# A change to a kernel

A Trainium2 kernel in Tile for eight cores. Each change is traced through the code before it is run; then its result is given, and at the end why.

## The inputs

From the reference program:

~~~python
D_MODEL = 2048
BATCH = 1
SEQ = 256
DEPTH = 1
CHUNK = 64
Q_BLOCK = 128
EPS = 1e-6
MIX_WIDTH = D_MODEL
N_GROUPS = 4
GROUP_WIDTH = MIX_WIDTH // N_GROUPS
CONV_WIDTH = 3
POOL_WINDOWS = (2, 4, 8, 16)
POOL_GROUP_DIM = GROUP_WIDTH // len(POOL_WINDOWS)
GLA_HEADS = 4
GLA_VALUE_DIM = GROUP_WIDTH // GLA_HEADS
GLA_KEY_DIM = GLA_VALUE_DIM // 2
GLA_RANK = 16
GLA_TAU = 16.0
FOX_HEADS = 4
FOX_HEAD_DIM = GROUP_WIDTH // FOX_HEADS
FOX_GATE_BIAS = 3.0
D_FF = -(-8 * D_MODEL // (3 * 256)) * 256
IN_SPLITS = (
    GROUP_WIDTH, GROUP_WIDTH, GROUP_WIDTH,
    GROUP_WIDTH,
    GLA_HEADS * GLA_KEY_DIM, GLA_HEADS * GLA_KEY_DIM, GROUP_WIDTH, GROUP_WIDTH, GLA_RANK,
    GROUP_WIDTH, GROUP_WIDTH, GROUP_WIDTH, FOX_HEADS,
)
IN_COLS = sum(IN_SPLITS)
kernel_name = 'hybrid_conv_pool_gla_fox_trunk'
_first_inputs = setup_float32
_narrow_inputs = setup_float32
~~~

The reference program's inputs, by name, type and shape, before any split over the cores:

~~~text
x: bfloat16 [1, 256, 2048]
norm_mix_g: bfloat16 [1, 2048]
w_in: bfloat16 [1, 2048, 5140]
conv_w: bfloat16 [1, 3, 1, 512]
pool_w: bfloat16 [1, 4, 128, 128]
pool_scale: bfloat16 [1, 512]
gla_w_decay: bfloat16 [1, 16, 256]
gla_b_decay: bfloat16 [1, 256]
gla_out_g: bfloat16 [1, 128]
fox_q_g: bfloat16 [1, 128]
fox_k_g: bfloat16 [1, 128]
fox_b_f: bfloat16 [1, 4]
w_out: bfloat16 [1, 2048, 2048]
norm_ffn_g: bfloat16 [1, 2048]
w_gate: bfloat16 [1, 2048, 5632]
w_up: bfloat16 [1, 2048, 5632]
w_down: bfloat16 [1, 5632, 2048]
~~~

## The kernel

This version passes the check below.

~~~python
import contextlib
import numpy as np
import ml_dtypes
from concourse import bass, mybir
BF = mybir.dt.bfloat16
F32 = mybir.dt.float32
U8 = mybir.dt.uint8
AF = mybir.ActivationFunctionType
OP = mybir.AluOpType
AX = mybir.AxisListType
EPS = 1e-6
ALL = ("core_a", "core_b", "hbm")
O_CB, O_CC, O_CH, O_PU = 0, 512, 1024, 1536
O_GQ, O_GK, O_GV, O_GG, O_GA = 2048, 2304, 2560, 3072, 3584
O_FQ, O_FK, O_FV, O_FF = 3600, 4112, 4624, 5136
def input_shard_spec():
    return {
        "w_out": (None, None, ALL),
        "w_gate": (None, None, ALL),
        "w_up": (None, None, ALL),
        "w_down": (None, None, ALL),
        "norm_ffn_g": (None, ALL),
    }
def _consts():
    t = np.arange(128)
    ident = np.eye(128, dtype=np.float32)
    tri = (t[:, None] <= t[None, :]).astype(np.float32)
    causal = np.where(t[None, :] <= t[:, None], 0.0, -1e30).astype(np.float32)
    cf = np.concatenate([ident, tri, causal], axis=1)
    band = np.zeros((128, 4, 384), np.float32)
    T = np.arange(256)
    for g, w in enumerate((2, 4, 8, 16)):
        full = ((T[:, None] <= T[None, :]) & (T[:, None] > T[None, :] - w)).astype(np.float32)
        full = full / np.minimum(T + 1, w)[None, :].astype(np.float32) - np.eye(256, dtype=np.float32)
        band[:, g, 0:256] = full[0:128, :]
        band[:, g, 256:384] = full[128:256, 128:256]
    ml = np.zeros((128, 384), np.uint8)
    mu = np.zeros((128, 256), np.uint8)
    S = np.arange(256)
    full_l = S[:, None] <= S[None, :]
    full_u = (S[:, None] > S[None, :]) & (S[:, None] // 64 == S[None, :] // 64)
    ml[:, 0:256] = full_l[0:128, :]
    ml[:, 256:384] = full_l[128:256, 128:256]
    mu[:, 0:128] = full_u[0:128, 0:128]
    mu[:, 128:256] = full_u[128:256, 128:256]
    return (
        cf,
        ident.astype(ml_dtypes.bfloat16),
        band.reshape(128, 4 * 384).astype(ml_dtypes.bfloat16),
        np.concatenate([ml, mu], axis=1),
    )
def kernel(tc, ins, outs):
    with tc.manual_schedule():
        _body(tc, ins, outs)
def _body(tc, ins, outs):
    nc = tc.nc
    out = outs[0]
    V, A, G, T, S = nc.vector, nc.scalar, nc.gpsimd, nc.tensor, nc.sync
    groups = [list(range(8))]
    pid = nc.partition_id()
    role = pid % 4
    pr = pid // 4
    cf_np, ib_np, band_np, msk_np = _consts()
    cf_d = nc.inline_tensor(cf_np, name="cf")
    ib_d = nc.inline_tensor(ib_np, name="ib")
    band_d = nc.inline_tensor(band_np, name="band")
    msk_d = nc.inline_tensor(msk_np, name="msk")
    SYNC = mybir.DependencyInfo(mybir.DependencyClass.Sync, mybir.DependencyReason.DATA)
    x = ins["x"][0]
    win = ins["w_in"][0].rearrange("(kt p) n -> p kt n", p=128)
    with contextlib.ExitStack() as es:
        P = es.enter_context(tc.tile_pool(name="sb", bufs=1))
        FT = es.enter_context(tc.tile_pool(name="ft", bufs=1))
        PS = es.enter_context(tc.tile_pool(name="ps", bufs=1, space=bass.MemoryType.PSUM))
        def mmt():
            return PS.tile([128, 512], F32, name="mm", tag="mm", bufs=6)
        def tpt(dt=BF):
            return PS.tile([128, 1024] if dt == BF else [128, 512], dt, name="tp", tag="tp", bufs=2)
        xs = P.tile([128, 16, 256], BF, name="xs")
        xg = P.tile([128, 16, 256], BF, name="xg")
        ysl = [P.tile([128, 2, 128], BF, name=f"ysl{b}") for b in range(2)]
        yall = [P.tile([128, 8, 256], BF, name=f"yall{b}") for b in range(2)]
        wo = P.tile([128, 16, 256], BF, name="wo")
        wgu = P.tile([128, 16, 1408], BF, name="wgu")
        wr = P.tile([128, 12288], BF, name="wr")
        wd = wr[:, 0:10240].rearrange("p (r t n) -> p r t n", r=8, t=5)
        wdt = wr[:, 10240:12288].rearrange("p (r n) -> p r n", r=8)
        xown = P.tile([128, 2, 256], BF, name="xown")
        gmix = P.tile([16, 128], BF, name="gmix")
        gm = P.tile([128, 16], F32, name="gm")
        gffn = P.tile([128, 2], BF, name="gffn")
        cf = P.tile([128, 384], F32, name="cf")
        identf, trif, causal = cf[:, 0:128], cf[:, 128:256], cf[:, 256:384]
        identb = P.tile([128, 128], BF, name="identb")
        t3 = P.tile([128, 384], BF, name="t3")
        cmask = P.tile([128, 384], F32, name="cmask")
        onesb = P.tile([128, 128], BF, name="onesb")
        onesf = P.tile([128, 128], F32, name="onesf")
        epst = P.tile([128, 1], F32, name="epst")
        rtok = P.tile([128, 2], F32, name="rtok")
        rb = P.tile([128, 256], F32, name="rb")
        rd = P.tile([128, 2, 128], F32, name="rd")
        junk = P.tile([128, 128], F32, name="junk")
        warm = P.tile([128, 512], BF, name="warm")
        wq_ = wr[:, 0:4096].rearrange("p (k n) -> p k n", k=16)
        wk_ = wr[:, 4096:8192].rearrange("p (k n) -> p k n", k=16)
        wv_ = wr[:, 8192:12288].rearrange("p (k n) -> p k n", k=16)
        w4_ = wgu[:, :, 448:704]
        w0 = P.tile([128, 16, 16], BF, name="w0")
        par = P.tile([128, 12], BF, name="par")
        bf_ = P.tile([128, 4], BF, name="bf_")
        wdec = P.tile([16, 128], BF, name="wdec")
        msk = P.tile([128, 640], U8, name="msk")
        bt = P.tile([128, 2, 384], BF, name="bt")
        pw = P.tile([128, 2, 128], BF, name="pw")
        bdec, og, qg, cw, psc = par[:, 0:1], par[:, 1:2], par[:, 2:4], par[:, 4:10].rearrange("p (a j) -> p a j", a=2), par[:, 10:12]
        A.dma_start(out=identb[:], in_=ib_d[:, :])
        for c in range(2):
            S.dma_start_transpose(out=xs[:, 8 * c : 8 * c + 8, :], in_=x[:, 1024 * c : 1024 * (c + 1)])
        b0, b1, b3 = role % 2, role // 2, role // 3
        def sel(r0, r1, r2, r3):
            e = b0 * (r1 - r0) + b1 * (r2 - r0) + b3 * (r3 - r2 - r1 + r0) + r0
            return e
        half = sel(128, 256, 256, 256)
        def wl(dst, base, n, mid=lambda: None):
            off = S.snap(base + pr * half).with_bounds(min_val=0, max_val=5140 - n)
            for a, b in ((0, 8), (8, 16)):
                S.dma_start(out=dst[:, a:b, :], in_=win[:, a:b, bass.ds(off, n)])
                if a == 0:
                    mid()
        wl(
            wq_,
            sel(O_GQ, O_CC, O_PU, O_FQ),
            256,
            lambda: S.dma_start(out=w0[:], in_=win[:, :, bass.ds(S.snap(sel(O_GA, 5124, 5124, 5124)).with_bounds(min_val=0, max_val=5124), 16)]),
        )
        wl(wk_, sel(O_GK, O_CH, O_PU, O_FK), 256)
        vb = S.snap(sel(O_GV, O_CB, O_PU, O_FV) + pr * 256).with_bounds(min_val=0, max_val=4884)
        for a, b in ((0, 8), (8, 16)):
            S.dma_start(out=wv_[:, a:b, :], in_=win[:, a:b, bass.ds(vb, 256)])
        G.memset(warm[:], 0.0)
        G.dma_start(out=gmix[:], in_=ins["norm_mix_g"][0].rearrange("(k p) -> k p", p=128))
        G.dma_start(out=cf[:], in_=cf_d[:, :])
        G.memset(onesf[:], 1.0)
        G.memset(epst[:], EPS)
        G.memset(onesb[:], 1.0)
        G.memset(t3[:, 256:384], 1.0)
        G.memset(cmask[:, 128:256], 0.0)
        G.dma_start(out=bdec, in_=ins["gla_b_decay"][0][bass.ds(pr * 128, 128)].unsqueeze(1))
        G.dma_start(out=wdec[:], in_=ins["gla_w_decay"][0][:, bass.ds(pr * 128, 128)])
        G.dma_start(out=qg[:, 0:1], in_=ins["fox_q_g"][0].unsqueeze(1))
        G.dma_start(out=bf_[:], in_=ins["fox_b_f"][0].partition_broadcast(128))
        G.dma_start(out=qg[:, 1:2], in_=ins["fox_k_g"][0].unsqueeze(1))
        G.dma_start(out=msk[:], in_=msk_d[:, :])
        G.dma_start(out=og, in_=ins["gla_out_g"][0].unsqueeze(1))
        for i in range(2):
            G.tensor_copy(t3[:, 128 * i : 128 * i + 128], trif)
            G.tensor_copy(cmask[:, 256 * i : 256 * i + 128], causal)
        def heat(n, w=512, pw_=None):
            pw_ = mmt() if pw_ is None else pw_
            for _ in range(n):
                T.matmul(pw_[:, 0:w], lhsT=warm[:, 0:128], rhs=warm[:, 0:w], start=True, stop=True)
        def rsq(o, i, scale, tmp):
            A.activation(tmp, i, AF.Ln, bias=epst[0 : tmp.shape[0]], scale=scale)
            A.activation(o, tmp, AF.Exp, scale=-0.5)
        sst = P.tile([128, 2], F32, name="sst")
        tln = P.tile([128, 2], F32, name="tln")
        def prep_rd():
            for b in range(2):
                V.tensor_scalar(rd[:, b, :], identf, rtok[:, b : b + 1], None, OP.mult)
        def prep_rb():
            pb = tpt(F32)
            for b in range(2):
                T.matmul(pb[:, 128 * b : 128 * b + 128], lhsT=onesf[:], rhs=rd[:, b, :], start=True, stop=True)
            V.tensor_copy(rb[:], pb[:, 0:256])
        def prep():
            A.preload_act_table_set("natural_log_exp_and_others")
            gps = tpt()
            T.transpose(gps[:, 0:16], gmix[:], identb[0:16, 0:16])
            V.tensor_copy(gm[:], gps[:, 0:16])
            pgr = [mmt(), mmt()]
            for kt in range(16):
                if kt == 8:
                    heat(1)
                for b in range(2):
                    xb = xs[:, kt, 128 * b : 128 * b + 128]
                    T.matmul(pgr[b][:, 0:128], lhsT=xb, rhs=xb, start=(kt == 0), stop=(kt == 15))
                if kt % 3 == 2:
                    A.activation(xg[:, kt, :], xs[:, kt, :], AF.Copy, scale=gm[:, kt : kt + 1])
                else:
                    V.tensor_scalar(xg[:, kt, :], xs[:, kt, :], gm[:, kt : kt + 1], None, OP.mult)
            heat(3)
            for b in range(2):
                V.scalar_tensor_tensor(junk[:], pgr[b][:, 0:128], 1.0, identf, OP.mult, OP.mult, accum_out=sst[:, b : b + 1])
            rsq(rtok[:], sst[:], 1.0 / 2048, tln[:])
        rb2 = rb[:].unsqueeze(1).broadcast_to([128, 2, 256])
        def v2(ps):
            return ps[:].rearrange("p (a t) -> p a t", a=2)
        def zT(ps, off, w, c0, n):
            for kt in range(16):
                T.matmul(ps[0:n, off : off + 256], lhsT=w[:, kt, c0 : c0 + n], rhs=xg[:, kt, :], start=(kt == 0), stop=(kt == 15))
        def zN(ps, off, w, n, b):
            for kt in range(16):
                T.matmul(ps[:, off : off + n], lhsT=xg[:, kt, 128 * b : 128 * b + 128], rhs=w[:, kt, 0:n], start=(kt == 0), stop=(kt == 15))
        def mm_k(ps, w, j, k0, k1):
            for kt in range(k0, k1):
                T.matmul(ps[:, 0:256], lhsT=w[:, kt, 128 * j : 128 * j + 128], rhs=xg[:, kt, :], start=(kt == 0), stop=(kt == 15))
        def gla(p, W):
            sc = W.tile([128, 2, 384], BF, name="sc")
            V.memset(sc[:], 0.0)
            S.dma_start(out=w4_[:, 0:8, :], in_=win[:, 0:8, bass.ds(p * 256 + O_GG, 256)])
            S.dma_start(out=w4_[:, 8:16, :], in_=win[:, 8:16, bass.ds(p * 256 + O_GG, 256)])
            prep()
            wa, wq, wk, wg, wv = w0, wq_, wk_, w4_, wv_
            bdf = W.tile([128, 1], F32, name="bdf")
            pq = mmt()
            mm_k(pq, wq, 0, 0, 8)
            pa = mmt()
            for b in range(2):
                zN(pa, 16 * b, wa, 16, b)
            an = W.tile([128, 2, 16], BF, name="an")
            for b in range(2):
                V.tensor_scalar(an[:, b, :], pa[:, 16 * b : 16 * b + 16], rtok[:, b : b + 1], None, OP.mult)
            prep_rd()
            V.tensor_copy(bdf[:], bdec)
            pat = tpt()
            for b in range(2):
                T.transpose(pat[0:16, 128 * b : 128 * b + 128], an[:, b, :], identb[:])
            aT = W.tile([16, 256], BF, name="aT")
            V.tensor_copy(aT[:], pat[0:16, 0:256])
            prep_rb()
            pl = mmt()
            T.matmul(pl[:, 0:256], lhsT=wdec[:], rhs=aT[:], start=True, stop=True)
            mm_k(pq, wq, 0, 8, 16)
            pk = mmt()
            mm_k(pk, wk, 0, 0, 16)
            ab = W.tile([128, 256], F32, name="ab")
            A.activation(ab[:], pl[:, 0:256], AF.Abs, bias=bdf[:])
            A.activation(ab[:], ab[:], AF.Exp, scale=-1.0)
            A.activation(ab[:], ab[:], AF.Ln, bias=onesf[:, 0:1])
            la = W.tile([128, 256], F32, name="la")
            V.tensor_scalar(la[:], pl[:, 0:256], bdf[:], 0.0, OP.add, OP.min)
            V.tensor_tensor(la[:], la[:], ab[:], OP.subtract)
            C = W.tile([128, 256], F32, name="C")
            V.tensor_tensor_scan(C[:], onesf[:, 0:1].broadcast_to([128, 256]), la[:], 0.0, OP.mult, OP.add)
            C4 = C[:].rearrange("p (n t) -> p n t", n=4)
            D = W.tile([128, 256], F32, name="D")
            D4 = D[:].rearrange("p (n t) -> p n t", n=4)
            V.tensor_tensor(D4, C4, C4[:, :, 31:32].broadcast_to([128, 4, 64]), OP.subtract)
            V.tensor_scalar(D[:], D[:], 1360.0, -1360.0, OP.min, OP.max)
            mid = W.tile([128, 4], F32, name="mid")
            V.tensor_scalar(mid[:].unsqueeze(2), C4[:, :, 31:32], 1.0 / 16, None, OP.mult)
            Ep = W.tile([128, 256], BF, name="Ep")
            En = W.tile([128, 256], BF, name="En")
            EX = W.tile([128, 4, 128], BF, name="EX")
            A.activation(EX[:, 0, 0:64], C[:, 0:64], AF.Exp, scale=-1.0 / 16, bias=mid[:, 1:2])
            A.activation(EX[:, 1, :], C[:, 0:128], AF.Exp, scale=-1.0 / 16, bias=mid[:, 2:3])
            A.activation(EX[:, 2, :], C[:, 0:128], AF.Exp, scale=-1.0 / 16, bias=mid[:, 3:4])
            A.activation(EX[:, 3, 0:64], C[:, 128:192], AF.Exp, scale=-1.0 / 16, bias=mid[:, 3:4])
            A.activation(En[:], D[:], AF.Exp, scale=-1.0 / 16)
            A.activation(Ep[:], D[:], AF.Exp, scale=1.0 / 16)
            qT = W.tile([128, 256], BF, name="qT")
            kT = W.tile([128, 256], BF, name="kT")
            V.scalar_tensor_tensor(qT[:], pq[:, 0:256], 0.125, rb[:], OP.mult, OP.mult)
            V.tensor_copy(EX[:, 0, 64:128], En[:, 64:128])
            V.tensor_copy(EX[:, 3, 64:128], En[:, 192:256])
            V.tensor_tensor(kT[:], pk[:, 0:256], rb[:], OP.mult)
            QL = W.tile([128, 256], BF, name="QL")
            QU = W.tile([128, 256], BF, name="QU")
            KL = W.tile([128, 256], BF, name="KL")
            KU = W.tile([128, 256], BF, name="KU")
            KX = W.tile([128, 4, 128], BF, name="KX")
            V.tensor_tensor(QL[:], qT[:], Ep[:], OP.mult)
            V.tensor_tensor(KL[:], kT[:], En[:], OP.mult)
            V.tensor_tensor(KX[:, 0:3, :], EX[:, 0:3, :], kT[:, 0:128].unsqueeze(1).broadcast_to([128, 3, 128]), OP.mult)
            V.tensor_tensor(KX[:, 3, :], EX[:, 3, :], kT[:, 128:256], OP.mult)
            V.tensor_tensor(QU[:], qT[:], En[:], OP.mult)
            V.tensor_tensor(KU[:], kT[:], Ep[:], OP.mult)
            vt = W.tile([128, 2, 256], BF, name="vt")
            pv = [mmt(), mmt()]
            def vm(b, k0, k1):
                for kt in range(k0, k1):
                    T.matmul(pv[b][:, 0:256], lhsT=xg[:, kt, 128 * b : 128 * b + 128], rhs=wv[:, kt, :], start=(kt == 0), stop=(kt == 15))
            vm(0, 0, 8)
            vm(1, 0, 8)
            vm(0, 8, 16)
            pss = [mmt(), mmt()]
            pus = [tpt(F32), tpt(F32)]
            for h in range(2):
                r0, r1 = 64 * h, 64 * h + 64
                ps = pss[h]
                T.matmul(ps[:, 0:64], lhsT=KL[r0:r1, 0:128], rhs=QL[r0:r1, 0:64], start=True, stop=True)
                T.matmul(ps[:, 64:128], lhsT=KX[r0:r1, 0, :], rhs=QL[r0:r1, 64:128], start=True, stop=True)
                T.matmul(ps[:, 128:192], lhsT=KX[r0:r1, 1, :], rhs=QL[r0:r1, 128:192], start=True, stop=True)
                T.matmul(ps[:, 192:256], lhsT=KX[r0:r1, 2, :], rhs=QL[r0:r1, 192:256], start=True, stop=True)
                T.matmul(ps[:, 256:320], lhsT=KL[r0:r1, 128:256], rhs=QL[r0:r1, 128:192], start=True, stop=True)
                T.matmul(ps[:, 320:384], lhsT=KX[r0:r1, 3, :], rhs=QL[r0:r1, 192:256], start=True, stop=True)
            for h in range(2):
                r0, r1 = 64 * h, 64 * h + 64
                for b in range(2):
                    T.matmul(pus[h][:, 128 * b : 128 * b + 128], lhsT=KU[r0:r1, 128 * b : 128 * b + 128], rhs=QU[r0:r1, 128 * b : 128 * b + 128], start=True, stop=True)
            for h in range(2):
                V.copy_predicated(sc[:, h, :], msk[:, 0:384], pss[h][:, 0:384])
            for h in range(2):
                V.copy_predicated(sc[:, h, 0:128], msk[:, 384:512], pus[h][:, 0:128])
                V.copy_predicated(sc[:, h, 256:384], msk[:, 512:640], pus[h][:, 128:256])
            vm(1, 8, 16)
            V.tensor_scalar(vt[:, 0, :], pv[0][:, 0:256], rtok[:, 0:1], None, OP.mult)
            A.activation(vt[:, 1, :], pv[1][:, 0:256], AF.Copy, scale=rtok[:, 1:2])
            pg = [mmt(), mmt()]
            mm_k(pg[0], wg, 0, 0, 8)
            sq = W.tile([128, 2, 256], BF, name="sq")
            rs = W.tile([128, 2, 256], F32, name="rs")
            og_ = W.tile([128, 2, 256], F32, name="og_")
            po = mmt()
            for b in range(2):
                for h in range(2):
                    d = po[:, 256 * b + 128 * h : 256 * b + 128 * h + 128]
                    T.matmul(d, lhsT=vt[:, 0, 128 * h : 128 * h + 128], rhs=sc[:, h, 128 * b : 128 * b + 128], start=True, stop=(b == 0))
                    if b:
                        T.matmul(d, lhsT=vt[:, 1, 128 * h : 128 * h + 128], rhs=sc[:, h, 256:384], start=False, stop=True)
            A.activation(sq[:].rearrange("p b f -> p (b f)"), po[:], AF.Square)
            mm_k(pg[1], wg, 1, 0, 5)
            pn = tpt(F32)
            T.matmul(pn[:], lhsT=onesb[:], rhs=sq[:].rearrange("p b f -> p (b f)"), start=True, stop=True)
            rsf = rs[:].rearrange("p b f -> p (b f)")
            rsq(rsf, pn[:], 1.0 / 128, rsf)
            A.preload_act_table_set("silu_and_others")
            V.scalar_tensor_tensor(og_[:].rearrange("p b f -> p (b f)"), po[:], og, rsf, OP.mult, OP.mult)
            mm_k(pg[1], wg, 1, 5, 8)
            mm_k(pg[0], wg, 0, 8, 16)
            mm_k(pg[1], wg, 1, 8, 16)
            gz = W.tile([128, 2, 256], F32, name="gz")
            sg = W.tile([128, 2, 256], F32, name="sg")
            for j in range(2):
                V.tensor_tensor(gz[:, j, :], pg[j][:, 0:256], rb[:], OP.mult)
                A.activation(sg[:, j, :], gz[:, j, :], AF.Silu)
            for j in range(2):
                for b in range(2):
                    V.tensor_tensor(ysl[b][:, j, :], og_[:, b, 128 * j : 128 * j + 128], sg[:, j, 128 * b : 128 * b + 128], OP.mult)
        def fox(p, W):
            prep()
            wf, wq, wk, wv = w0[:, :, 12:16], wq_, wk_, wv_
            sq = [[W.tile([128, 256], BF, name=f"sq{i}{j}") for j in range(2)] for i in range(2)]
            rs = [[W.tile([128, 256], F32, name=f"rs{i}{j}") for j in range(2)] for i in range(2)]
            zn = [[W.tile([128, 256], BF, name=f"zn{i}{j}") for j in range(2)] for i in range(2)]
            def vm_k(ps, b, k0, k1):
                for kt in range(k0, k1):
                    T.matmul(ps[:, 0:256], lhsT=xg[:, kt, 128 * b : 128 * b + 128], rhs=wv[:, kt, :], start=(kt == 0), stop=(kt == 15))
            def nsq(i, j):
                A.activation(sq[i][j][:], pz[i][j][:, 0:256], AF.Square)
            def nh(i, j):
                pn = tpt(F32)
                T.matmul(pn[:, 0:256], lhsT=onesb[:], rhs=ed[:], start=True, stop=False)
                T.matmul(pn[:, 0:256], lhsT=onesb[:], rhs=sq[i][j][:], start=False, stop=True)
                A.activation(rs[i][j][:], pn[:, 0:256], AF.Ln, scale=1.0 / 128)
                A.activation(rs[i][j][:], rs[i][j][:], AF.Exp, scale=-0.5)
            def nz(i, j):
                V.scalar_tensor_tensor(zn[i][j][:], pz[i][j][:, 0:256], qg[:, i : i + 1], rs[i][j][:], OP.mult, OP.mult)
            lfb = [[W.tile([128, 2, 128], BF, name=f"lfb{h}{i}") for i in range(2)] for h in range(2)]
            def fbias(h):
                pl = mmt()
                for i in range(2):
                    T.matmul(pl[:, 0:384], lhsT=lfb[h][i][:, 0, :], rhs=t3[:], start=(i == 0), stop=False)
                    T.matmul(pl[:, 256:384], lhsT=lfb[h][i][:, 1, :], rhs=t3[:, 0:128], start=False, stop=False)
                return pl
            def logits(h, pl):
                T.matmul(pl[:, 0:128], lhsT=zn[0][h][:, 0:128], rhs=zn[1][h][:, 0:128], start=False, stop=False)
                T.matmul(pl[:, 128:384], lhsT=zn[0][h][:, 128:256], rhs=zn[1][h][:, :], start=False, stop=True)
            l = [W.tile([128, 384], F32, name=f"l{h}") for h in range(2)]
            mx = [W.tile([128, 2], F32, name=f"mx{h}") for h in range(2)]
            sm = [W.tile([128, 2], F32, name=f"sm{h}") for h in range(2)]
            e = [W.tile([128, 384], F32, name=f"e{h}") for h in range(2)]
            pb = [W.tile([128, 384], BF, name=f"pb{h}") for h in range(2)]
            pT = [W.tile([128, 384], BF, name=f"pT{h}") for h in range(2)]
            def softl(h, pl):
                V.scalar_tensor_tensor(l[h][:], pl[:, 0:384], 128.0**-0.5, cmask[:], OP.mult, OP.add)
            def softmax(h):
                V.tensor_reduce(mx[h][:, 1:2], l[h][:, 128:384], AX.X, OP.max, negate=True)
                A.activation(e[h][:, 128:384], l[h][:, 128:384], AF.Exp, bias=mx[h][:, 1:2], accum_out=sm[h][:, 1:2])
                V.tensor_reduce(mx[h][:, 0:1], l[h][:, 0:128], AX.X, OP.max, negate=True)
                A.activation(e[h][:, 0:128], l[h][:, 0:128], AF.Exp, bias=mx[h][:, 0:1], accum_out=sm[h][:, 0:1])
            def softnorm(h):
                V.reciprocal(sm[h][:], sm[h][:])
                V.tensor_scalar(pb[h][:, 0:128], e[h][:, 0:128], sm[h][:, 0:1], None, OP.mult)
                V.tensor_scalar(pb[h][:, 128:384], e[h][:, 128:384], sm[h][:, 1:2], None, OP.mult)
            def ptrans(h):
                pt = tpt()
                for i in range(3):
                    T.transpose(pt[:, 128 * i : 128 * i + 128], pb[h][:, 128 * i : 128 * i + 128], identb[:])
                A.copy(pT[h][:], pt[:, 0:384])
            pz = [[None, None], [None, None]]
            pz[0] = [mmt(), mmt()]
            for j in range(2):
                mm_k(pz[0][j], wq, j, 0, 8)
            pf = mmt()
            for b in range(2):
                zN(pf, 4 * b, wf, 4, b)
            mt = W.tile([128, 2], F32, name="mt")
            V.tensor_scalar(mt[:], sst[:], 128.0 * EPS / 2048, 128.0 * EPS * EPS, OP.mult, OP.add)
            ed = W.tile([128, 256], BF, name="ed")
            for b in range(2):
                V.tensor_scalar(ed[:, 128 * b : 128 * b + 128], identb[:], mt[:, b : b + 1], None, OP.mult)
            for j in range(2):
                mm_k(pz[0][j], wq, j, 8, 16)
            fz = W.tile([128, 2, 4], F32, name="fz")
            for b in range(2):
                V.scalar_tensor_tensor(fz[:, b, :], pf[:, 4 * b : 4 * b + 4], rtok[:, b : b + 1], bf_[:], OP.mult, OP.add)
            fl = W.tile([128, 2, 4], F32, name="fl")
            A.activation(fl[:], fz[:], AF.Abs)
            A.activation(fl[:], fl[:], AF.Exp, scale=-1.0)
            A.activation(fl[:], fl[:], AF.Ln, bias=onesf[:, 0:1])
            V.scalar_tensor_tensor(fl[:], fz[:], 0.0, fl[:], OP.min, OP.subtract)
            fsel = W.tile([128, 2, 2], F32, name="fsel")
            V.tensor_scalar(fsel[:], fl[:, :, bass.ds(p * 2, 2)], -(128.0**0.5), None, OP.mult)
            fhi = W.tile([128, 2, 2], BF, name="fhi")
            flo = W.tile([128, 2, 2], F32, name="flo")
            V.tensor_copy(fhi[:], fsel[:])
            V.tensor_tensor(flo[:], fsel[:], fhi[:], OP.subtract)
            for h in range(2):
                for i, f in enumerate((fhi, flo)):
                    V.tensor_copy(lfb[h][i][:], f[:, :, h : h + 1].broadcast_to([128, 2, 128]))
            nsq(0, 0)
            nsq(0, 1)
            pz[1] = [mmt(), mmt()]
            mm_k(pz[1][0], wk, 0, 0, 8)
            nh(0, 0)
            nz(0, 0)
            mm_k(pz[1][1], wk, 1, 0, 8)
            nh(0, 1)
            nz(0, 1)
            pls = [fbias(0), fbias(1)]
            mm_k(pz[1][0], wk, 0, 8, 16)
            nsq(1, 0)
            mm_k(pz[1][1], wk, 1, 8, 13)
            nh(1, 0)
            nz(1, 0)
            mm_k(pz[1][1], wk, 1, 13, 16)
            nsq(1, 1)
            vt = W.tile([128, 2, 256], BF, name="fvt")
            pv = [mmt(), mmt()]
            vm_k(pv[0], 0, 0, 2)
            vm_k(pv[0], 0, 2, 4)
            nh(1, 1)
            logits(0, pls[0])
            softl(0, pls[0])
            nz(1, 1)
            vm_k(pv[0], 0, 4, 10)
            logits(1, pls[1])
            softmax(0)
            softl(1, pls[1])
            softmax(1)
            softnorm(0)
            vm_k(pv[0], 0, 10, 16)
            A.activation(vt[:, 0, :], pv[0][:, 0:256], AF.Copy, scale=rtok[:, 0:1])
            vm_k(pv[1], 1, 0, 8)
            ptrans(0)
            softnorm(1)
            vm_k(pv[1], 1, 8, 16)
            V.tensor_scalar(vt[:, 1, :], pv[1][:, 0:256], rtok[:, 1:2], None, OP.mult)
            py = [mmt(), mmt()]
            ptrans(1)
            for h in range(2):
                for b in range(2):
                    d = py[b][:, 128 * h : 128 * h + 128]
                    T.matmul(d, lhsT=vt[:, 0, 128 * h : 128 * h + 128], rhs=pT[h][:, 128 * b : 128 * b + 128], start=True, stop=(b == 0))
                    if b:
                        T.matmul(d, lhsT=vt[:, 1, 128 * h : 128 * h + 128], rhs=pT[h][:, 256:384], start=False, stop=True)
            V.tensor_copy(ysl[0][:].rearrange("p a t -> p (a t)"), py[0][:, 0:256])
            A.copy(ysl[1][:].rearrange("p a t -> p (a t)"), py[1][:, 0:256])
        def conv(p, W):
            for j in range(3):
                S.dma_start(out=cw[:, :, j], in_=ins["conv_w"][0][j, 0, bass.ds(p * 256, 256)].rearrange("(a p) -> p a", p=128))
            prep()
            prep_rd()
            wc, wh, wb = wq_, wk_, wv_
            zs = []
            for i, w in enumerate((wc, wh, wb)):
                pz = mmt()
                for j in range(2):
                    zT(pz, 256 * j, w, 128 * j, 128)
                if i == 0:
                    prep_rb()
                z = W.tile([128, 2, 256], F32, name=f"cz{i}")
                V.tensor_tensor(z[:], v2(pz), rb2, OP.mult)
                zs.append(z)
                if i == 1:
                    u = W.tile([128, 2, 258], F32, name="u")
                    V.memset(u[:, :, 0:2], 0.0)
                    V.tensor_tensor(u[:, :, 2:258], zs[0][:], zs[1][:], OP.mult)
                    cv = W.tile([128, 2, 256], F32, name="cv")
                    for a in range(2):
                        V.tensor_scalar(cv[:, a, :], u[:, a, 2:258], cw[:, a, 2:3], None, OP.mult)
                        V.scalar_tensor_tensor(cv[:, a, :], u[:, a, 1:257], cw[:, a, 1:2], cv[:, a, :], OP.mult, OP.add)
                        V.scalar_tensor_tensor(cv[:, a, :], u[:, a, 0:256], cw[:, a, 0:1], cv[:, a, :], OP.mult, OP.add)
            for b in range(2):
                tk = slice(128 * b, 128 * b + 128)
                V.tensor_tensor(ysl[b][:], zs[2][:, :, tk], cv[:, :, tk], OP.mult)
        def pool(p, W):
            S.dma_start(out=bt[:], in_=band_d[:, :].rearrange("p (g t) -> p g t", g=4)[:, bass.ds(p * 2, 2), :])
            S.dma_start(out=pw[:], in_=ins["pool_w"][0][bass.ds(p * 2, 2)].rearrange("g c d -> c g d"))
            S.dma_start(out=psc, in_=ins["pool_scale"][0][bass.ds(p * 256, 256)].rearrange("(a p) -> p a", p=128))
            prep()
            wp = wq_
            pz = mmt()
            put = W.tile([128, 2, 256], BF, name="put")
            for b in range(2):
                zN(pz, 256 * b, wp, 256, b)
                V.tensor_scalar(put[:, b, :], pz[:, 256 * b : 256 * b + 256], rtok[:, b : b + 1], None, OP.mult)
            pd = mmt()
            for g in range(2):
                T.matmul(pd[:, 256 * g : 256 * g + 256], lhsT=put[:, 0, 128 * g : 128 * g + 128], rhs=bt[:, g, 0:256], start=True, stop=False)
                T.matmul(pd[:, 256 * g + 128 : 256 * g + 256], lhsT=put[:, 1, 128 * g : 128 * g + 128], rhs=bt[:, g, 256:384], start=False, stop=True)
            dT = W.tile([128, 512], BF, name="dT")
            A.copy(dT[:], pd[:])
            py = mmt()
            for g in range(2):
                T.matmul(py[:, 256 * g : 256 * g + 256], lhsT=pw[:, g, :], rhs=dT[:, 256 * g : 256 * g + 256], start=True, stop=True)
            for b in range(2):
                for g in range(2):
                    V.tensor_scalar(ysl[b][:, g, :], py[:, 256 * g + 128 * b : 256 * g + 128 * b + 128], psc[:, g : g + 1], None, OP.mult)
        bodies = (gla, conv, pool, fox)
        for arm in tc.Switch({e.engine: role for e in (T, V, A, S)}, n=4):
            with tc.tile_pool(name=f"wk{arm}", bufs=1) as W:
                bodies[arm](pr, W)
        wgv = ins["w_gate"][0].rearrange("(kt p) n -> p kt n", p=128)
        wuv = ins["w_up"][0].rearrange("(kt p) n -> p kt n", p=128)
        wdv = ins["w_down"][0].rearrange("(r q) n -> r q n", r=8)
        def gl_(a, b, k0, k1):
            return S.dma_start(out=wgu[:, k0:k1, a:b], in_=wgv[:, k0:k1, a:b])
        def ul_(a, b, k0, k1):
            o = 768 + a if a < 640 else 704
            return S.dma_start(out=wgu[:, k0:k1, o : o + b - a], in_=wuv[:, k0:k1, a:b])
        def dl_(r):
            return S.dma_start(out=wd[:, r, :, :], in_=wdv[r, 0:640, :].rearrange("(t p) n -> p t n", p=128))
        def gated(fs):
            n = G.nop()
            for f in fs:
                tc.add_manual_dep(f().ins, n.ins.name, SYNC)
        S.dma_start(out=wo[:], in_=ins["w_out"][0].rearrange("(kt p) n -> p kt n", p=128))
        S.dma_start(out=xown[:], in_=x[:, bass.ds(pid * 256, 256)].rearrange("(b p) d -> p b d", p=128))
        S.dma_start(out=gffn[:], in_=ins["norm_ffn_g"][0].rearrange("(a p) -> p a", p=128))
        gl_(0, 256, 0, 8)
        gl_(0, 256, 8, 16)
        ul_(0, 256, 0, 8)
        hallt = P.tile([128, 2, 8, 256], BF, name="hall")
        hall = [hallt[:, b] for b in range(2)]
        hida = P.tile([128, 5, 8, 256], BF, name="hida")
        hidt = P.tile([128, 8, 128], BF, name="hidt")
        sall = P.tile([8, 256], F32, name="sall")
        oall = [P.tile([128, 8, n], BF, name=f"oall{n}{i}") for i, n in enumerate((256, 128, 64, 64))]
        h32 = [P.tile([128, 256], F32, name=f"h32{b}") for b in range(2)]
        htok = P.tile([128, 2, 256], F32, name="htok")
        hg = [P.tile([128, 2, 128], BF, name=f"hg{b}") for b in range(2)]
        hsq = P.tile([128, 2, 256], BF, name="hsq")
        srow = P.tile([1, 256], F32, name="srow")
        r2 = P.tile([128, 256], F32, name="r2")
        shared = [yall[0][:], yall[1][:], hallt[:], hida[:], hidt[:], sall[:]] + [o[:] for o in oall]
        with tc.collective(replica_groups=groups, shared_outs=shared, sems=15) as cc:
            sm = list(cc.sems)
            incs = [cc.remote_dma_broadcast_einops(yall[b][:], ysl[b][:].rearrange("p a f -> p (a f)"), remote_sem=sm[b], repeat="R p f -> S p R f") for b in range(2)]
            gated([lambda: ul_(0, 256, 8, 16), lambda: gl_(256, 704, 0, 4)])
            A.preload_act_table_set("natural_log_exp_and_others")
            ktof = (8, 0, 4, 12)
            phs = []
            hinc = []
            pw_ = mmt()
            T.matmul(pw_[:, 0:256], lhsT=warm[:, 0:128], rhs=wgu[:, 15, 0:256], start=True, stop=True)
            heat(8, pw_=pw_)
            for b in range(2):
                cc.wait_inc(sm[b], incs[b], acquire=[yall[b][:]])
                ph = mmt()
                phs.append(ph)
                for ct in range(2):
                    d = ph[:, 128 * ct : 128 * ct + 128]
                    T.matmul(d, lhsT=xown[:, b, 128 * ct : 128 * ct + 128], rhs=identb[:], start=True, stop=False)
                    for r in range(8):
                        for j in range(2):
                            kt = ktof[r % 4] + 2 * (r // 4) + j
                            T.matmul(d, lhsT=wo[:, kt, 128 * ct : 128 * ct + 128], rhs=yall[b][:, r, 128 * j : 128 * j + 128], start=False, stop=(r == 7 and j == 1))
                for ct in range(2):
                    V.tensor_scalar(hg[b][:, ct, :], ph[:, 128 * ct : 128 * ct + 128], gffn[:, ct : ct + 1], None, OP.mult)
                hinc.append(cc.remote_dma_broadcast_einops(hall[b], hg[b][:].rearrange("p a f -> p (a f)"), remote_sem=sm[2 + b], repeat="R p f -> S p R f"))
                A.activation(hsq[:, b, :], ph[:, 0:256], AF.Square)
                V.tensor_copy(h32[b][:], ph[:, 0:256])
            def gu(pg, t, b, up):
                c = 128 * t + (768 if up else 0)
                o = 256 if up else 0
                for kt in range(16):
                    tk = slice(128 * (kt % 2), 128 * (kt % 2) + 128)
                    if b is None:
                        d, r_ = pg[:, o : o + 256].rearrange("p (b f) -> p b f", b=2), hallt[:, :, kt // 2, tk]
                    else:
                        d, r_ = pg[:, o + 128 * b : o + 128 * b + 128], hallt[:, b, kt // 2, tk]
                    T.matmul(d, lhsT=wgu[:, kt, c : c + 128], rhs=r_, start=(kt == 0), stop=(kt == 15))
            def stats():
                pss = mmt()
                for b in range(2):
                    for ct in range(2):
                        T.matmul(pss[0:1, 128 * b : 128 * b + 128], lhsT=onesb[:, 0:1], rhs=hsq[:, b, 128 * ct : 128 * ct + 128], start=(ct == 0), stop=(ct == 1))
                V.tensor_copy(srow[:], pss[0:1, 0:256])
                return cc.remote_dma_broadcast_einops(sall[:], srow[:], remote_sem=sm[4], repeat="R p f -> S (R p) f")
            def restok():
                pht = mmt()
                for b in range(2):
                    for ct in range(2):
                        T.transpose(pht[:, 256 * b + 128 * ct : 256 * b + 128 * ct + 128], h32[b][:, 128 * ct : 128 * ct + 128], identf)
                V.tensor_copy(htok[:].rearrange("p b f -> p (b f)"), pht[:])
            for t in range(6):
                pg = mmt()
                if t == 0:
                    for b in range(2):
                        cc.wait_inc(sm[2 + b], hinc[b], acquire=[hall[b]])
                        gu(pg, t, b, False)
                        gu(pg, t, b, True)
                        if b == 0:
                            sinc = stats()
                            gated(
                                [lambda: gl_(256, 704, 4, 8), lambda: gl_(256, 704, 8, 12), lambda: gl_(256, 704, 12, 16), lambda: ul_(256, 640, 0, 4), lambda: ul_(256, 640, 4, 8), lambda: ul_(256, 640, 8, 12), lambda: ul_(256, 640, 12, 16), lambda: ul_(640, 704, 0, 16)]
                                + [lambda r=r: dl_(r) for r in range(8)]
                                + [lambda i=i: S.dma_start(out=wdt[64 * i : 64 * i + 64], in_=wdv[:, 640:704, :].rearrange("r p n -> p r n")) for i in range(2)]
                            )
                    cc.wait_inc(sm[4], sinc, acquire=[sall[:]])
                    pst = mmt()
                    T.matmul(pst[:, 0:256], lhsT=onesf[0:8, :], rhs=sall[:], start=True, stop=True)
                    rsq(r2[:], pst[:, 0:256], 1.0 / 2048, r2[:])
                    A.preload_act_table_set("silu_and_others")
                else:
                    gu(pg, t, None, False)
                    if t < 5:
                        gu(pg, t, None, True)
                if t < 5:
                    n, pgt, put = 128, pg[:, 0:256], pg[:, 256:512]
                else:
                    n, pgt, put = 64, pg[0:64, 0:256], pg[64:128, 0:256]
                gt = FT.tile([128, 256], F32, name="gt", bufs=2)
                ut = FT.tile([128, 256], F32, name="ut", bufs=2)
                V.tensor_tensor(gt[0:n], pgt, r2[0:n], OP.mult)
                A.activation(gt[0:n], gt[0:n], AF.Silu)
                V.tensor_tensor(ut[0:n], put, r2[128 - n : 128] if t == 5 else r2[:], OP.mult)
                hd = FT.tile([128, 256], BF, name=f"hd{t}")
                if t < 5:
                    V.tensor_tensor(hd[:], gt[:], ut[:], OP.mult)
                else:
                    for b in range(2):
                        V.tensor_tensor(hd[64 * b : 64 * b + 64, 0:128], gt[0:64, 128 * b : 128 * b + 128], ut[0:64, 128 * b : 128 * b + 128], OP.mult)
                dst = hida[:, t, :, :] if t < 5 else hidt[:]
                inc = cc.remote_dma_broadcast_einops(dst, hd[:] if t < 5 else hd[:, 0:128], remote_sem=sm[5 + t], repeat="R p f -> S p R f")
                cc.wait_inc(sm[5 + t], inc, acquire=[dst])
                if t == 1:
                    restok()
            pieces = ((0, 0, 256), (1, 0, 128), (1, 128, 192), (1, 192, 256))
            pos = [mmt() for _ in pieces]
            def down(i, t, r, start, stop):
                b, c0, c1 = pieces[i]
                if t < 5:
                    l_, r_ = hida[:, t, r, 128 * b : 128 * b + 128], wd[:, r, t, c0:c1]
                else:
                    l_, r_ = hidt[64 * b : 64 * b + 64, r, :], wdt[64 * b : 64 * b + 64, r, c0:c1]
                T.matmul(pos[i][:, 0 : c1 - c0], lhsT=l_, rhs=r_, start=start, stop=stop)
            for i, (b, c0, c1) in enumerate(pieces):
                n = c1 - c0
                po = pos[i]
                for t in range(5):
                    for r in range(8):
                        down(i, t, r, i == 0 and t == 0 and r == 0, i > 0 and t == 4 and r == 7)
                if i == 0:
                    for r in range(8):
                        down(0, 5, r, False, r == 7)
                        for k in range(1, len(pieces)):
                            down(k, 5, r, r == 0, False)
                osb = FT.tile([128, n], BF, name=f"osb{i}")
                V.tensor_tensor(osb[:], po[:, 0:n], htok[:, b, c0:c1], OP.add)
                inc = cc.remote_dma_broadcast_einops(oall[i][:], osb[:], remote_sem=sm[11 + i], repeat="R p f -> S p R f")
                cc.wait_inc(sm[11 + i], inc, acquire=[oall[i][:]])
                S.dma_start(out=out[0, 128 * b : 128 * b + 128, :].rearrange("t (r f) -> t r f", r=8)[:, :, c0:c1], in_=oall[i][:])
~~~

## The check

Each version is built for the chip and then run in the instruction-level simulator with its race detector on. The run must end, and the outputs must be finite and agree with the reference within bounds. A version can fail by a data race, a semaphore race, a deadlock, NaN or inf, wrong values, a read of memory that it has not written, or a refusal by the build. The simulator fills memory that was never written with NaN and refuses most reads of bytes that still belong to an earlier tile. Tile gives a tile its slot at its first write; tiles of one tag take their slots in the order in which the code first writes them, while other ready work may be reordered; a deadlock over slots is found when the kernel is built.

## Change 1, to the kernel above

~~~diff
--- before.py
+++ after.py
@@ -83,9 +83,8 @@
         wo = P.tile([128, 16, 256], BF, name="wo")
         wgu = P.tile([128, 16, 1408], BF, name="wgu")
         wr = P.tile([128, 12288], BF, name="wr")
-        wd = wr[:, 0:10240].rearrange("p (r t n) -> p r t n", r=8, t=5)
+        wd = wr[:, 0:10240].rearrange("p (t r n) -> p t r n", r=8, t=5)
         wdt = wr[:, 10240:12288].rearrange("p (r n) -> p r n", r=8)
-        xown = P.tile([128, 2, 256], BF, name="xown")
         gmix = P.tile([16, 128], BF, name="gmix")
         gm = P.tile([128, 16], F32, name="gm")
         gffn = P.tile([128, 2], BF, name="gffn")
@@ -526,29 +525,36 @@
         wgv = ins["w_gate"][0].rearrange("(kt p) n -> p kt n", p=128)
         wuv = ins["w_up"][0].rearrange("(kt p) n -> p kt n", p=128)
         wdv = ins["w_down"][0].rearrange("(r q) n -> r q n", r=8)
-        def gl_(a, b, k0, k1):
-            return S.dma_start(out=wgu[:, k0:k1, a:b], in_=wgv[:, k0:k1, a:b])
-        def ul_(a, b, k0, k1):
-            o = 768 + a if a < 640 else 704
-            return S.dma_start(out=wgu[:, k0:k1, o : o + b - a], in_=wuv[:, k0:k1, a:b])
-        def dl_(r):
-            return S.dma_start(out=wd[:, r, :, :], in_=wdv[r, 0:640, :].rearrange("(t p) n -> p t n", p=128))
+        def gu_(src, o, a, b, k0, k1):
+            return S.dma_start(out=wgu[:, k0:k1, o : o + b - a], in_=src[:, k0:k1, a:b])
+        def gA(k0, k1):
+            return gu_(wgv, 0, 0, 320, k0, k1)
+        def uB(k0, k1):
+            return gu_(wuv, 320, 256, 704, k0, k1)
+        def gB(k0, k1):
+            return gu_(wgv, 768, 320, 704, k0, k1)
+        def uA(k0, k1):
+            return gu_(wuv, 1152, 0, 256, k0, k1)
+        frow = (0, 128, 320, 448, 576)
+        gcol = (0, 128, 768, 896, 1024, 256)
+        ucol = (1152, 1280, 384, 512, 640)
+        def dl_(t):
+            return S.dma_start(out=wd[:, t, :, :], in_=wdv[:, frow[t] : frow[t] + 128, :].rearrange("r p n -> p r n"))
         def gated(fs):
             n = G.nop()
             for f in fs:
                 tc.add_manual_dep(f().ins, n.ins.name, SYNC)
         S.dma_start(out=wo[:], in_=ins["w_out"][0].rearrange("(kt p) n -> p kt n", p=128))
-        S.dma_start(out=xown[:], in_=x[:, bass.ds(pid * 256, 256)].rearrange("(b p) d -> p b d", p=128))
         S.dma_start(out=gffn[:], in_=ins["norm_ffn_g"][0].rearrange("(a p) -> p a", p=128))
-        gl_(0, 256, 0, 8)
-        gl_(0, 256, 8, 16)
-        ul_(0, 256, 0, 8)
+        gA(0, 8)
+        gA(8, 16)
+        uA(0, 8)
         hallt = P.tile([128, 2, 8, 256], BF, name="hall")
         hall = [hallt[:, b] for b in range(2)]
         hida = P.tile([128, 5, 8, 256], BF, name="hida")
         hidt = P.tile([128, 8, 128], BF, name="hidt")
         sall = P.tile([8, 256], F32, name="sall")
-        oall = [P.tile([128, 8, n], BF, name=f"oall{n}{i}") for i, n in enumerate((256, 128, 64, 64))]
+        oall = [P.tile([128, 8, n], BF, name=f"oall{n}{i}") for i, n in enumerate((256, 256))]
         h32 = [P.tile([128, 256], F32, name=f"h32{b}") for b in range(2)]
         htok = P.tile([128, 2, 256], F32, name="htok")
         hg = [P.tile([128, 2, 128], BF, name=f"hg{b}") for b in range(2)]
@@ -556,13 +562,14 @@
         srow = P.tile([1, 256], F32, name="srow")
         r2 = P.tile([128, 256], F32, name="r2")
         shared = [yall[0][:], yall[1][:], hallt[:], hida[:], hidt[:], sall[:]] + [o[:] for o in oall]
-        with tc.collective(replica_groups=groups, shared_outs=shared, sems=15) as cc:
+        with tc.collective(replica_groups=groups, shared_outs=shared, sems=13) as cc:
             sm = list(cc.sems)
             incs = [cc.remote_dma_broadcast_einops(yall[b][:], ysl[b][:].rearrange("p a f -> p (a f)"), remote_sem=sm[b], repeat="R p f -> S p R f") for b in range(2)]
-            gated([lambda: ul_(0, 256, 8, 16), lambda: gl_(256, 704, 0, 4)])
+            gated([lambda: uA(8, 16)])
             A.preload_act_table_set("natural_log_exp_and_others")
             ktof = (8, 0, 4, 12)
             phs = []
+            xo = pid * 2
             hinc = []
             pw_ = mmt()
             T.matmul(pw_[:, 0:256], lhsT=warm[:, 0:128], rhs=wgu[:, 15, 0:256], start=True, stop=True)
@@ -573,7 +580,7 @@
                 phs.append(ph)
                 for ct in range(2):
                     d = ph[:, 128 * ct : 128 * ct + 128]
-                    T.matmul(d, lhsT=xown[:, b, 128 * ct : 128 * ct + 128], rhs=identb[:], start=True, stop=False)
+                    T.matmul(d, lhsT=identb[:], rhs=xs[:, bass.ds(xo + ct, 1), 128 * b : 128 * b + 128], start=True, stop=False)
                     for r in range(8):
                         for j in range(2):
                             kt = ktof[r % 4] + 2 * (r // 4) + j
@@ -584,7 +591,7 @@
                 A.activation(hsq[:, b, :], ph[:, 0:256], AF.Square)
                 V.tensor_copy(h32[b][:], ph[:, 0:256])
             def gu(pg, t, b, up):
-                c = 128 * t + (768 if up else 0)
+                c = ucol[t] if up else gcol[t]
                 o = 256 if up else 0
                 for kt in range(16):
                     tk = slice(128 * (kt % 2), 128 * (kt % 2) + 128)
@@ -612,14 +619,14 @@
                     for b in range(2):
                         cc.wait_inc(sm[2 + b], hinc[b], acquire=[hall[b]])
                         gu(pg, t, b, False)
-                        gu(pg, t, b, True)
                         if b == 0:
                             sinc = stats()
                             gated(
-                                [lambda: gl_(256, 704, 4, 8), lambda: gl_(256, 704, 8, 12), lambda: gl_(256, 704, 12, 16), lambda: ul_(256, 640, 0, 4), lambda: ul_(256, 640, 4, 8), lambda: ul_(256, 640, 8, 12), lambda: ul_(256, 640, 12, 16), lambda: ul_(640, 704, 0, 16)]
-                                + [lambda r=r: dl_(r) for r in range(8)]
-                                + [lambda i=i: S.dma_start(out=wdt[64 * i : 64 * i + 64], in_=wdv[:, 640:704, :].rearrange("r p n -> p r n")) for i in range(2)]
+                                [lambda k=k: f(k, k + 4) for f in (gB, uB) for k in (0, 4, 8, 12)]
+                                + [lambda t=t: dl_(t) for t in range(5)]
+                                + [lambda i=i: S.dma_start(out=wdt[64 * i : 64 * i + 64], in_=wdv[:, 256:320, :].rearrange("r p n -> p r n")) for i in range(2)]
                             )
+                        gu(pg, t, b, True)
                     cc.wait_inc(sm[4], sinc, acquire=[sall[:]])
                     pst = mmt()
                     T.matmul(pst[:, 0:256], lhsT=onesf[0:8, :], rhs=sall[:], start=True, stop=True)
@@ -654,10 +661,11 @@
             def down(i, t, r, start, stop):
                 b, c0, c1 = pieces[i]
                 if t < 5:
-                    l_, r_ = hida[:, t, r, 128 * b : 128 * b + 128], wd[:, r, t, c0:c1]
+                    l_, r_ = hida[:, t, r, 128 * b : 128 * b + 128], wd[:, t, r, c0:c1]
                 else:
                     l_, r_ = hidt[64 * b : 64 * b + 64, r, :], wdt[64 * b : 64 * b + 64, r, c0:c1]
                 T.matmul(pos[i][:, 0 : c1 - c0], lhsT=l_, rhs=r_, start=start, stop=stop)
+            oinc = []
             for i, (b, c0, c1) in enumerate(pieces):
                 n = c1 - c0
                 po = pos[i]
@@ -671,6 +679,8 @@
                             down(k, 5, r, r == 0, False)
                 osb = FT.tile([128, n], BF, name=f"osb{i}")
                 V.tensor_tensor(osb[:], po[:, 0:n], htok[:, b, c0:c1], OP.add)
-                inc = cc.remote_dma_broadcast_einops(oall[i][:], osb[:], remote_sem=sm[11 + i], repeat="R p f -> S p R f")
-                cc.wait_inc(sm[11 + i], inc, acquire=[oall[i][:]])
-                S.dma_start(out=out[0, 128 * b : 128 * b + 128, :].rearrange("t (r f) -> t r f", r=8)[:, :, c0:c1], in_=oall[i][:])
+                oinc.append(cc.remote_dma_broadcast_einops(oall[b][:, :, c0:c1], osb[:], remote_sem=sm[11 + b], repeat="R p f -> S p R f"))
+                if c1 == 256:
+                    cc.wait_inc(sm[11 + b], sum(oinc), acquire=[oall[b][:]])
+                    S.dma_start(out=out[0, 128 * b : 128 * b + 128, :].rearrange("t (r f) -> t r f", r=8), in_=oall[b][:])
+                    oinc = []
~~~

### Trace

1. Hunks in diff order.
 - `wd` is re-viewed as `p t r n` over `wr[:, 0:10240]`. Tile `xown` is removed.
 - The loaders become `gA`, `uB`, `gB`, `uA` over `wgu` columns, with tables `frow`, `gcol`, `ucol`, and `dl_` is now indexed by t.
 - The `xown` load goes. The early loads become `gA(0, 8)`, `gA(8, 16)`, `uA(0, 8)`.
 - `oall` becomes two tiles of 256 columns, and `sems=15` becomes 13.
 - The first `gated` holds only `uA(8, 16)`. `xo = pid * 2` is new.
 - The residual matmul now reads `xs` at a register-held index.
 - `gu` takes its columns from the tables. At t = 0 `stats()` and `gated` move ahead of the up matmuls. The gated list is rebuilt, and the `wdt` rows become 256:320.
 - `down` indexes `wd[:, t, r, ...]`.
 - Output broadcasts go to slices of `oall[b]` on `sm[11 + b]`, with one wait per b.

2. `wd` geometry: 5·8·256 = 10240 columns, the same span, and `wdt` still starts at 10240. `dl_(t)` writes `wd[:, t, :, :]`, shape [128, 8, 256], from `wdv[:, frow[t] : frow[t] + 128, :]` rearranged to p r n, also [128, 8, 256]. `down` reads `wd[:, t, r, c0:c1]`, so row p of tile t for shard r is the same on both sides.

3. Does the column map agree between loader and reader? By its definition `gA` fills 0:320 with gate 0:320. `uB` is meant for 320:768 with up 256:704, `gB` for 768:1152 with gate 320:704, and `uA` for 1152:1408 with up 0:256. The four widths are 320 + 448 + 384 + 256 = 1408, which tiles `wgu` exactly.
 - t = 0: gate at 0, up at 1152, giving rows 0:128 of both.
 - t = 2: gate at 768 is gate 320:448; up at 384 is up 256 + 64 = 320:448; `frow[2]` is 320.
 - t = 4: gate at 1024 is 576:704, up at 640 is 576:704, and `frow[4]` is 576.
 - t = 5: column 256 takes gate 256:320, then up 256:320 at 320:384, and `wdt` takes rows 256:320.
 The map is consistent, provided all four loaders run over kt 0:16.

4. Do all four run? `gA(0, 8)` and `gA(8, 16)` cover gA, and `uA(0, 8)` plus the gated `uA(8, 16)` cover uA. The rest comes from `[lambda k=k: f(k, k + 4) for f in (gB, uB) for k in (0, 4, 8, 12)]`.
 The lambda binds `k` as a default, but `f` is a free name. It refers to the comprehension's variable, which is looked up when the lambda is called. `gated(fs)` receives the finished list, and only then does `for f in fs:` call `f()`. That `f` belongs to `gated` and does not rebind the comprehension's name.
 At the end of the comprehension its `f` is `uB`. Trips by hand: entry 0 (k = 0, built while f was gB) calls `uB(0, 4)`; entry 3 calls `uB(12, 16)`; entry 4 calls `uB(0, 4)` again; entry 7 calls `uB(12, 16)` again. So uB is issued eight times and `gB` never.

5. Can anything else write `wgu[:, :, 768:1152]`? The gla arm writes `w4_ = wgu[:, :, 448:704]`, which is outside it. The early loads end at 320 or begin at 1152. The doubled uB loads cover 320:768 with identical bytes. No printed line writes 768:1152 on any core.
 Reader: at t = 2, `gu(pg, t, None, False)` takes `c = gcol[2] = 768` and uses `lhsT=wgu[:, kt, 768:896]` for kt 0 to 15. At t = 3 it is 896:1024 and at t = 4 1024:1152. The first bytes without a writer are met at t = 2, kt = 0. Trips t = 0 (columns 0 and 1152) and t = 1 (128 and 1280) read loaded bytes.

6. Is something met before that? The residual: `xs[:, bass.ds(xo + ct, 1), 128 * b : ...]` has kt = 2·pid + ct, from 0 to 15, inside 16. `xs` holds x transposed, so channel 128·kt + p sits in partition p, and core pid owns channels from 256·pid. With `lhsT=identb[:]` the product is that block unchanged, [channel, token], equal to what `xown` as lhsT gave. The moving operand is bf16 in SBUF with 128 free elements, and the register index is on the free dimension, so partitions still come from dim 0. `identb` is loaded and `xs` is never overwritten. Whether the builder wants explicit bounds on `xo + ct` is not shown; `fl[:, :, bass.ds(p * 2, 2)]` is a similar unsnapped form on another engine. No printed line refuses it.

7. The moved `stats()` reads `hsq`, for which both b halves were issued in the earlier loop. Its `pss` is a fresh `mm` tile. Gate b = 0 has finished its group (kt 15) in `pg` before the up group starts at column 256, so no accumulation group is open across another `start=True` in that bank. The Trainium skill's PSUM page makes a second first matmul clear the bits of the bank, but closed sums keep their data. This closes clean.

8. Outputs: `sm` indices reach 12 with 13 semaphores. For b = 0, `oinc` has one entry and c1 is 256, so the wait happens at once. For b = 1, pieces 128, 192 and 256 all raise `sm[12]`, and the wait takes the sum of all three, so no subset meets it. The slices 0:128, 128:192, 192:256 tile `oall[1]`. `oinc` is reset after each store. `oall` totals 512 columns times 8 as before, and dropping `xown` only frees space.

9. Do the repeated uB writes race? Both passes go to the same `wgu` tile through tracked DMAs issued from `S`, and Tile orders overlapping writes. The overlap with `w4_` predates this load, and it is ordered as a write after the gla arm's reads.

10. Weighing: the certain fault is step 4. On every schedule and every core, the t = 2 gate matmul takes its stationary operand from `wgu` columns 768:896, which nothing wrote. The cause is a read of never-written memory. The only earlier doubt is the builder's view of the register-indexed `xs` operand, which is merely possible. The forecast is a failure by the unwritten read.

Verdict before the run: it reads memory that it has not written, or goes out of bounds (chance of passing: 3 in 100).

### Result

The version read memory that it had not written, or went out of bounds.

~~~text
concourse.bass_interp.WorkerFailure: Worker process crashed during simulation: 1 (exit code 1), 2 (exit code 1), 3 (exit code 1), 4 (exit code 1), 5 (exit code 1), 6 (exit code 1), 7 (exit code 1), 8 (exit code 1)
Worker 1 raised RuntimeError: Attempt to read data for sbuf tensor wgu_119 (id: 13) accessed memory that's uninitialized
(The other workers' errors are in this exception's `raised`, and on stderr.)
~~~

## Trying a fix

Step 4 already found this fault: the lambdas bind `k` but look up `f` late, so all eight loads call `uB` and `gB` never runs. The message's uninitialized `wgu_119`, raised in worker 1 with all eight workers crashed, fits step 5's first reader, `wgu[:, kt, 768:896]` at t = 2. Binding `f` supplies the missing loads.

~~~diff
--- before.py
+++ after.py
@@ -623,5 +623,5 @@
                             sinc = stats()
                             gated(
-                                [lambda k=k: f(k, k + 4) for f in (gB, uB) for k in (0, 4, 8, 12)]
+                                [lambda f=f, k=k: f(k, k + 4) for f in (gB, uB) for k in (0, 4, 8, 12)]
                                 + [lambda t=t: dl_(t) for t in range(5)]
                                 + [lambda i=i: S.dma_start(out=wdt[64 * i : 64 * i + 64], in_=wdv[:, 256:320, :].rearrange("r p n -> p r n")) for i in range(2)]
~~~

With `f=f` bound at creation, four `gB` and four `uB` calls fill columns 768:1152 and 320:768 for all 16 kt, which completes the 1408 columns. The number of DMAs and the space stay the same. The remaining risk is what the first fault hid: the three broadcasts that share `sm[12]` under one wait, and the slices of `oall[1]` they write. The residual read of `xs` at a register index came before the crash in program order, so it is less of a worry. Chance of passing: 85 in 100.

The patched version passed the check.

The run confirms that binding `f` is enough for the check: the build, the race detector and the output comparison all accept the patched version, which was not run on a chip. The patch cures the fault and gives up nothing of the change. The neighbouring lambdas over `t` and `i` already bind their names, so no other place needs mending.

## Why change 1 failed

The deciding rule comes from Python, the language the code is written in: a default argument is evaluated when the lambda is created, and a free name when it is called. Before the change each deferred load named its loader outright, as in `lambda: gl_(256, 704, 4, 8)`, so no loop variable chose the function; the loop-built entries bound theirs with `r=r` and `i=i`.

A chip would be harmed: the gate products of t = 2, 3 and 4 would use whatever bytes lay there. No chip was run.

The trace in hindsight. Step 4 decided it, by calling the entries by hand. Its counts recompute: 2 loaders times 4 ranges is 8 calls. Step 3's widths 320 + 448 + 384 + 256 give 1408.

Step 8 is loose where it says that "the wait happens at once": `cc.wait_inc` only declares the count and holds no engine, and it is the output store's read of `oall[b]` that waits for it.

The patched version keeps the register-indexed `xs` operand of step 6, the early `stats()` of step 7, and the three broadcasts counted on `sm[12]` of step 8, so the check accepts all three. Step 9's duplicate loads are gone there, since each loader now runs once per range.

To carry over. When loads are deferred as lambdas built in a comprehension, check that every loop name in the body is bound when the lambda is created, for example as a default, and call the list by hand to see that each loader really runs.
